# A change to a kernel

A Trainium2 kernel in raw Bass. Each change is traced through the code before it is run; then its result is given, and at the end why.

## The inputs

From the reference program:

~~~python
D_MODEL = 2048
BATCH = 1
SEQ = 256
DEPTH = 1
CHUNK = 64
Q_BLOCK = 128
MIX_WIDTH = D_MODEL
ATTN_WIDTH = MIX_WIDTH // 2
RET_WIDTH = MIX_WIDTH - ATTN_WIDTH
ATTN_HEADS = 8
HEAD_DIM = ATTN_WIDTH // ATTN_HEADS
KV_HEADS = 2
KV_WIDTH = KV_HEADS * HEAD_DIM
IDX_HEADS = 16
IDX_DIM = 64
TOPK_MAX = 256
RET_HEADS = 8
RET_DK = RET_WIDTH // RET_HEADS
RET_DV = RET_WIDTH // RET_HEADS
ROT_BASE = 10000.0
N_GROUPS = 4
EXPERTS_PER_GROUP = 8
N_EXPERTS = N_GROUPS * EXPERTS_PER_GROUP
TOP_EXPERTS = 2
EXPERT_FF = D_MODEL // 4
EPS = 1e-6
IN_SPLITS = (ATTN_WIDTH, KV_WIDTH, KV_WIDTH,
             IDX_HEADS * IDX_DIM, IDX_DIM, IDX_HEADS,
             RET_WIDTH, RET_WIDTH, RET_WIDTH, RET_WIDTH)
IN_WIDTH = sum(IN_SPLITS)
kernel_name = "hybrid_dsa_retention_hmoe"
_drawn_inputs = setup_inputs
def setup_inputs(seed: int = 0) -> dict:
    key = jax.random.key(seed)
    ks = jax.random.split(key, 16)
    f32 = jnp.float32
    def nrm(k, shape, fan_in):
        return jax.random.normal(k, shape, f32) * (fan_in ** -0.5)
    def gain(k, shape):
        return 1.0 + 0.01 * jax.random.normal(k, shape, f32)
    return {
        "x": jax.random.normal(ks[0], (BATCH, SEQ, D_MODEL), f32),
        "norm1_g": gain(ks[1], (DEPTH, D_MODEL)),
        "w_in": nrm(ks[2], (DEPTH, D_MODEL, IN_WIDTH), D_MODEL),
        "q_norm_g": gain(ks[3], (DEPTH, HEAD_DIM)),
        "k_norm_g": gain(ks[4], (DEPTH, HEAD_DIM)),
        "idx_k_ln_w": gain(ks[5], (DEPTH, IDX_DIM)),
        "idx_k_ln_b": 0.01 * jax.random.normal(ks[6], (DEPTH, IDX_DIM), f32),
        "ret_norm_g": gain(ks[7], (DEPTH, RET_WIDTH)),
        "w_out": nrm(ks[8], (DEPTH, MIX_WIDTH, D_MODEL), MIX_WIDTH),
        "norm2_g": gain(ks[9], (DEPTH, D_MODEL)),
        "w_group": nrm(ks[10], (DEPTH, D_MODEL, N_GROUPS), D_MODEL),
        "w_router": nrm(ks[11], (DEPTH, N_GROUPS, D_MODEL, EXPERTS_PER_GROUP), D_MODEL),
        "w1": nrm(ks[12], (DEPTH, N_EXPERTS, D_MODEL, EXPERT_FF), D_MODEL),
        "w3": nrm(ks[13], (DEPTH, N_EXPERTS, D_MODEL, EXPERT_FF), D_MODEL),
        "w2": nrm(ks[14], (DEPTH, N_EXPERTS, EXPERT_FF, D_MODEL), EXPERT_FF),
    }
def setup_inputs(seed=0):
    import zlib
    import numpy as np
    out = dict(_drawn_inputs(seed))
    spreads = {}
    factors = {'q_norm_g': 5.297,
     'k_norm_g': 6.074,
     'idx_k_ln_b': 4.309,
     'ret_norm_g': 4.447,
     'norm2_g': 3.047}
    for name, (base, spread) in spreads.items():
        noise = np.random.default_rng([zlib.crc32(name.encode()), seed]).standard_normal(out[name].shape)
        drawn = base * np.exp(spread * noise) if base else spread * noise
        out[name] = __import__('jax').numpy.asarray(drawn.astype(out[name].dtype))
    for name, factor in factors.items():
        out[name] = (out[name] * factor).astype(out[name].dtype)
    return out
~~~

## The kernel

This version passes the check below. Parts that the changes do not touch are left out, as marked.

~~~python
import math
from contextlib import ExitStack
import numpy as np
import concourse.bass as bass
from concourse import mybir
F32 = mybir.dt.float32
F32R = mybir.dt.float32r
I32 = mybir.dt.int32
U32 = mybir.dt.uint32
ALU = mybir.AluOpType
ACT = mybir.ActivationFunctionType
AX = mybir.AxisListType.X
P = 128
SEQ, D = 256, 2048
TH = SEQ // P
C = D // P
# ... lines 17 to 26 left out
NB = 512
# ... lines 28 to 31 left out
TEAM = P // SLOTS
PAIRS = TEAM // 2
WIDE = FF // 2
TEAMS = EXPERTS // TEAM
# ... lines 36 to 40 left out
OUT_ORDER = ([(nb, e) for half in range(2) for nb in range(2) for e in range(4 * half, 4 * half + 4)]
             + [(nb, e) for nb in range(2, OUT_BLOCKS) for e in range(BLOCK_UNITS)])
UNITS = UNITS_IN + len(OUT_ORDER)
FLAT_FREE = 65
OUT_DONE = [UNITS_IN + OUT_ORDER.index((nb, BLOCK_UNITS - 1)) + 1 for nb in range(OUT_BLOCKS)]
RAW = 4
SPLIT = 4
NARROW = UNITS - 8
X_PARTS = TH
RING, EXTRA = 8, 4
UP_CHUNKS, DOWN_CHUNKS = 4 * TEAM, 2 * TEAM
TEAM_CHUNKS = UP_CHUNKS + DOWN_CHUNKS
LAST_GROUP = TEAM_CHUNKS - TEAM
LAST_PIECES = [(0, 2, 0, 2), (0, 1, 2, 2), (1, 1, 2, 2)]
STORES = [(0, 2), (2, 1), (3, 1)]
IDENT, BEFORE, ONES, COS, SIN, REL, IOTA = 0, 128, 256, 384, 512, 640, 896
GID = IOTA + SEQ + 8
CONSTS = GID + EXPERTS
SSQ, RSTD, QKS, QKR, MU, VAR, M8, NEG, SUM, RCP, RETS, RETR, EPS_AT, SSQ2, RSTD2, SLOT_RSTD = (
# ... lines 60 to 70 stand in the diff
    return 3 if slot % 2 == 0 else 1
def first_landed(k):
    earlier = (*range(RING), *range(RING + EXTRA, k + 1))
    return 16 * sum(first_parts(i) for i in earlier if (first_slot(i) if i < RING else i % RING) == chunk_slot(k))
def chunk_landed(k):
    slot = chunk_slot(k)
    before = k // RING if slot % 2 == 0 else 0
    return 16 * (FIRST_FILLS[slot] - fills(slot) + before + 1)
def build(nc, x, norm1_g, w_in, q_norm_g, k_norm_g, idx_k_ln_w, idx_k_ln_b, ret_norm_g, w_out,
          norm2_g, w_group, w_router, w1, w3, w2, consts, out):
    ctx = ExitStack()
    with ctx:
        def sb(name, shape, dt=F32):
            return ctx.enter_context(nc.sbuf_tensor(name, shape, dt))
        def sem(name):
            return ctx.enter_context(nc.semaphore(name))
        base = (nc.sbuf_base + 31) // 32 * 32
        ring = sb("ring", [P, RING, 4096])
# ... lines 89 to 115 left out
        g2_col = sb("g2_col", [P, C])
        g2_gate = sb("g2_gate", [P, C])
        place = sb("place", [P, 4096])
        ps = ctx.enter_context(nc.psum_tensor("ps", [P, 8, 512], F32))
        proj = flat[:, :].rearrange("p (t n) -> p t n", t=TH)
        ident = const[:, IDENT:IDENT + P]
        before = const[:, BEFORE:BEFORE + P]
# ... lines 123 to 128 left out
        extra = [xs_flat, spare[0], spare[1], place[:, :]]
# ... lines 130 to 180 left out
        h_e = side_buf[:, 4096:6144].rearrange("p (c s) -> p c s", c=C)
        y_sb = side_buf[:, 0:2048]
        pick_p = const[:, COS:COS + 256].rearrange("p (t e s) -> p t e s", t=TH, e=TEAM)
# ... lines 184 to 186 left out
        hm = side_buf[:, 2816:3328]
        hm_T = side_buf[:, 3328:3840].rearrange("p (j s) -> p j s", j=J)
        def hm_lhsT(m, j):
            at = SLOTS * (2 * (m % 2) + j // 2)
            return hm_T[:, 2 * (m // 2) + j % 2, at:at + SLOTS]
        out_t = out.rearrange("b (t p) d -> p (b t) d", p=P)
        x_t = x.rearrange("b (t p) d -> p (b t) d", p=P)
        w_in_v = w_in.rearrange("l (c p) n -> p (l c) n", p=P)
        w_out_v = w_out.rearrange("l (c p) n -> p (l c) n", p=P)
        w1_v = w1.rearrange("l e (p c) f -> (l e) p (c f)", c=C)
        w3_v = w3.rearrange("l e (p c) f -> (l e) p (c f)", c=C)
        w2_v = w2.rearrange("l e (h p s) n -> (l e) h p (s n)", h=2, s=2)
        z_done = sem("z_done")
        extra_landed = [sem(f"extra_landed{i}") for i in range(EXTRA)]
        landed = [sem(f"landed{i}") for i in range(RING)]
        x_in = [sem(f"x_in{i}") for i in range(X_PARTS)]
        ident_in, const_in, g1_in, gains_in = sem("ident_in"), sem("const_in"), sem("g1_in"), sem("gains_in")
# ... lines 204 to 210 stand in the diff
        unit_used = sem("unit_used")
        z_turned = sem("z_turned")
        zT_hi_done, zT_lo_done = sem("zT_hi_done"), sem("zT_lo_done")
        zT_by_act, zT_by_dve = sem("zT_by_act"), sem("zT_by_dve")
        warmed, ssq_done, root_done, rstd_ready = sem("warmed"), sem("ssq_done"), sem("root_done"), sem("rstd_ready")
        evacuated = sem("evacuated")
        qk_ssq, qk_root, qk_done = sem("qk_ssq"), sem("qk_root"), sem("qk_done")
        qk_squared, qk_scaled = sem("qk_squared"), sem("qk_scaled")
        ik_var, ik_root = sem("ik_var"), sem("ik_root")
        eps_set = sem("eps_set")
        index_ready, rotated = sem("index_ready"), sem("rotated")
        bank_full, act_freed, dve_freed = sem("bank_full"), sem("act_freed"), sem("dve_freed")
        relu_read = sem("relu_read")
        scored, exp_done, prob_ready = sem("scored"), sem("exp_done"), sem("prob_ready")
        decay_ready, inner_ready = sem("decay_ready"), sem("inner_ready")
        ret_ssq, ret_root, ret_ready = sem("ret_ssq"), sem("ret_root"), sem("ret_ready")
        x2_done, first_half_done = sem("x2_done"), sem("first_half_done")
# ... lines 228 to 234 left out
        pick_ready, gather_done, h_e_ready = sem("pick_ready"), sem("gather_done"), sem("h_e_ready")
# ... lines 236 to 242 left out
        units = [(th, pair) for th in range(TH) for pair in range(HEADS // 2)]
        def s(*us):
            return [("s", u, "dve") for u in us]
        def a(kind, *what):
            return [(kind, w, "act") for w in what]
        uses = a("gr", 0) + a("ik", 0) + a("iq", 0, 1, 2, 3)
        uses += a("dots", *[(0, jj, par) for jj in range(2) for par in range(2)])
        uses += a("dots", *[(1, jj, par) for jj in range(4) for par in range(2)])
        uses += a("ak", 0) + a("aq", 0, 1, 2, 3) + s(0, 1) + a("pt", 0, 1) + s(2, 3)
        uses += a("o", 0, 1) + a("pt", 2, 3) + a("o", 2, 3) + s(4, 5) + a("pt", 4, 5) + s(6, 7)
        uses += a("o", 4, 5) + a("pt", 6, 7) + a("o", 6, 7)
        uses += a("rq", 0, 1, 2, 3) + a("rk", 0, 1, 2, 3)
        uses += [("rs", hh, "inner") for hh in range(HEADS)] + a("ro", 0, 1, 2, 3)
        uses += [("rt", k, "dve") for k in range(4)]
        number = {(kind, what): n for n, (kind, what, _) in enumerate(uses)}
        rt_turned = number[("rt", 3)] + 1
        def freed(n):
            who = uses[n][2]
            signal = {"act": act_freed, "dve": dve_freed, "inner": inner_ready}[who]
            return signal, sum(1 for w in uses[:n + 1] if w[2] == who)
        def bank(kind, what):
            return ps[:, 4 + number[(kind, what)] % 4, :]
        def zT_part(nb, th):
            return zT[:, nb % 2, :, th * P:(th + 1) * P]
        def block_cols(pos):
            return IN_BLOCKS[pos]
        def unit(u):
            if u >= UNITS_IN:
                nb, e = OUT_ORDER[u - UNITS_IN]
                return BLOCKS + nb, (2 * e, 2 * e + 1), NB
            pos, e = u // BLOCK_UNITS, u % BLOCK_UNITS
            return pos, (2 * e, 2 * e + 1), block_cols(pos)[1]
        def split_slot(u):
            return u % SPLIT if u < NARROW else u % 2
        def split(part, u):
            at = part[split_slot(u) // 2] + split_slot(u) % 2 * 1024
            return w_split[:, at:at + 2 * unit(u)[2]]
        def raw(u):
            n = 2 * unit(u)[2]
            at = u // 2 % RAW * 2048 + u % 2 * n
            return raw_buf[:, at:at + n]
        def width(th):
# ... lines 285 to 287 left out
        def _(sp):
            def load_x(th):
                sp.dma_start(xs[:, th, :], x_t[:, th, :]).then_inc(x_in[th], 16)
            sp.dma_start(ident, consts[:, IDENT:IDENT + P]).then_inc(ident_in, 16)
            load_x(0)
            load_x(1)
            def load(k, number, dst=None, signal=None):
                if k < UP_CHUNKS:
                    pair, up, half, m = k // 8, k // 4 % 2, k // 2 % 2, k % 2
                    expert = bass.ds(number * TEAM + 2 * pair + m, 1)
                    src = (w3_v if up else w1_v)[expert, :, half * 4096:(half + 1) * 4096]
                else:
                    half, m = (k - UP_CHUNKS) // TEAM, k % TEAM
                    src = w2_v[bass.ds(number * TEAM + m, 1), half]
                if dst is None:
                    dst, signal = ring[:, chunk_slot(k), :], landed[chunk_slot(k)]
                sp.dma_start(dst, src.rearrange("o p n -> (o p) n")).then_inc(signal, 16)
            def load_matrix(k, number):
                pair, up, m = k // 8, k // 4 % 2, k // 2 % 2
                src = (w3_v if up else w1_v)[bass.ds(number * TEAM + 2 * pair + m, 1)]
# ... lines 308 to 322 stand in the diff
                else:
                    load(k, 0, extra[k - RING][:, 0:4096], extra_landed[k - RING])
            for q in range(UNITS // 2):
                if q == 5:
                    for dst, src in ((gain_q, q_norm_g), (gain_k, k_norm_g), (ln_w, idx_k_ln_w), (ln_b, idx_k_ln_b)):
                        sp.dma_start(dst, src.partition_broadcast(P).rearrange("p l n -> p (l n)")).then_inc(gains_in, 16)
                    sp.dma_start(gr_rows[:, :], ret_norm_g.rearrange("l (h d) -> (l h) d", d=HD)).then_inc(ret_gain_in, 16)
                    sp.dma_start(const[:, P:CONSTS], consts[:, P:CONSTS]).then_inc(const_in, 16)
                if q == 40:
                    load_first(11)
                if q == 63:
                    sp.wait_ge(ret_ready, 2)
                    sp.dma_start(g2_col[:, :], norm2_g.rearrange("l (p c) -> p (l c)", c=C)).then_inc(g2_in, 16)
                    sp.dma_start(g2_gate[:, :].rearrange("p (q c) -> p q c", q=4),
                                 norm2_g.rearrange("l (q p c) -> p (l q) c", q=4, c=4)).then_inc(g2_in, 16)
                    sp.dma_start(stage_g.rearrange("p (q n) -> p q n", q=4),
                                 w_group.rearrange("l (q p c) g -> p (l q) (c g)", q=4, c=4)).then_inc(router_in, 16)
# ... lines 340 to 342 left out
                if q >= RAW:
                    sp.wait_ge(lo_done, 2 * (q - RAW) + 2)
                at = raw_buf[:, q % RAW * 2048:(q % RAW + 1) * 2048]
                if 2 * q >= UNITS_IN:
                    nb, e = OUT_ORDER[2 * q - UNITS_IN]
                    src, c, col, n = w_out_v, 2 * e, nb * NB, NB
                else:
                    col, n = block_cols(q // 4)
                    src, c = w_in_v, q % 4 * 4
                if q == 0:
                    sp.dma_start(at[:, 0:2 * n].rearrange("p (c n) -> p c n", c=2),
                                 src[:, c:c + 2, col:col + n]).then_inc(raw_first, 16)
                    sp.dma_start(at[:, 2 * n:4 * n].rearrange("p (c n) -> p c n", c=2),
                                 src[:, c + 2:c + 4, col:col + n]).then_inc(raw_landed[0], 16)
                else:
                    sp.dma_start(at[:, 0:4 * n].rearrange("p (c n) -> p c n", c=4),
                                 src[:, c:c + 4, col:col + n]).then_inc(raw_landed[q % RAW], 16)
# ... lines 360 to 366 stand in the diff
                    load_matrix(k, number)
            def team(it, number):
                matrices(it, number)
                for k in range(UP_CHUNKS, TEAM_CHUNKS):
                    sp.wait_ge(ring_used, it * TEAM_CHUNKS + (k - RING + 1))
                    load(k, number)
            def last_team(it):
                matrices(it, TEAMS - 1)
                for k in range(UP_CHUNKS, LAST_GROUP):
                    sp.wait_ge(ring_used, it * TEAM_CHUNKS + (k - RING + 1))
                    load(k, TEAMS - 1)
                for i, (j, rows, n, count) in enumerate(LAST_PIECES):
                    for m in range(TEAM):
                        k = LAST_GROUP + m
                        if i == 0:
                            sp.wait_ge(ring_used, it * TEAM_CHUNKS + (k - RING + 1))
                        src = w2_v[(TEAMS - 1) * TEAM + m, 1].rearrange("p (s n) -> p s n", s=2)
                        dst = ring[:, chunk_slot(k), :].rearrange("p (s n) -> p s n", s=2)
                        cols = slice(n * NB, (n + count) * NB)
                        sp.dma_start(dst[:, j:j + rows, cols], src[:, j:j + rows, cols]).then_inc(piece_in[i], 16)
                for n, count in STORES:
                    sp.wait_ge(added, it * 8 + (16 + TH * (n + count)))
                    cols = slice(n * NB, (n + count) * NB)
                    sp.dma_start(out_t[:, :, cols], xs[:, :, cols]).then_inc(stored, 16)
            def load_residual_place(cols):
                src = w1_v[2, :, 0:4096].rearrange("p (t n) -> p t n", t=TH)
                sp.dma_start(xs[:, :, cols], src[:, :, cols]).then_inc(extra_landed[0], 16)
            sp.wait_ge(z_done, OUT_BLOCKS)
            sp.wait_ge(z_turned, 8 + OUT_BLOCKS)
            sp.wait_ge(ssq_done, TH + OUT_BLOCKS)
            load_residual_place(slice(0, D // 2))
            sp.wait_ge(unit_used, NARROW)
            load_first(9)
# ... lines 400 to 434 stand in the diff
            with sp.Fori(1, TEAMS - 1) as it:
                team(it, it)
            sp.wait_ge(flag_ready, 1)
            over = sp.value_load(flag[0:1, 0:1], min_val=0, max_val=1)
            with sp.If(over > 0):
                team(TEAMS - 1, TEAMS - 1)
                with sp.Fori(1, PASSES - 1) as pass_:
                    with sp.Fori(0, TEAMS) as number:
                        team(pass_ * TEAMS + number, number)
                with sp.Fori(0, TEAMS - 1) as number:
                    team(number + (PASSES - 1) * TEAMS, number)
                last_team(PASSES * TEAMS - 1)
            with sp.Else():
                last_team(TEAMS - 1)
            sp.wait_ge(stored, 16 * len(STORES))
        @block.gpsimd
        def _(pool):
# ... lines 452 to 480 left out
            pool.wait_ge(ring_used, 3 * TEAM)
# ... lines 482 to 485 left out
        def _(act):
            def norm_root(dst, src, n, signal):
                nc.scalar.activation(dst, src, ACT.Sqrt, bias=st[:, EPS_AT:EPS_AT + 1], scale=1.0 / n).then_inc(signal, 1)
# ... lines 489 to 494 left out
            def round_z(k):
                act.wait_ge(z_turned, k + 1)
                for c in (2 * k, 2 * k + 1):
                    nc.scalar.activation(zhi(c), ps[:, k, c % 2 * 256:(c % 2 + 1) * 256],
                                         ACT.Copy, scale=g_col[:, c:c + 1]).then_inc(zT_hi_done, 1)
# ... lines 500 to 502 left out
            def round_unit(u):
# ... lines 504 to 509 left out
                elif u >= SPLIT:
                    act.wait_ge(unit_used, u - SPLIT + 1)
                nc.scalar.copy(split(W_HI, u), raw(u)).then_inc(hi_done, 1)
            def evacuate(pos):
                col, n = block_cols(pos)
                act.wait_ge(unit_used, BLOCK_UNITS * (pos + 1))
                for th in range(TH):
                    nc.scalar.activation(proj[:, th, col:col + n], ps[:, 2 * (pos % 2) + th, 0:n],
                                         ACT.Silu if col >= RG else ACT.Copy,
                                         scale=st[:, RSTD + th:RSTD + th + 1]).then_inc(evacuated, 1)
            def take(kind, what, dst, extra=None, func=None):
                act.wait_ge(bank_full, number[(kind, what)] + 1)
                if extra is not None:
                    act.wait_ge(*extra)
                src = bank(kind, what)
                src = src[:, 0:dst.shape[-1]] if len(dst.shape) == 2 else src
                if func is None:
                    nc.scalar.copy(dst, src).then_inc(act_freed, 1)
                else:
                    nc.scalar.activation(dst, src, func).then_inc(act_freed, 1)
# ... lines 530 to 555 left out
            def decays(*hs):
                for hh in hs:
                    if hh >= 4:
                        act.wait_ge(inner_ready, hh - 3)
                    nc.scalar.activation(decay[:, hh % 4, :], const[:, REL:REL + 256], ACT.Exp,
                                         scale=LOG_GAMMA[hh]).then_inc(decay_ready, 1)
            def square_x2(nb):
                for th in range(TH):
                    act.wait_ge(x2_done, 2 * nb + th + 1)
                    i = 2 * nb + th
                    if nb < OUT_BLOCKS - 2:
                        src, dst = xs[:, th, nb * NB:(nb + 1) * NB], half_buf[:, nb * 1024:nb * 1024 + NB]
                    else:
                        act.wait_ge(z_done, 2 * nb + th + 1)
                        src = z_block(th, nb)
                        dst = side_buf[:, 4096:4096 + NB].rearrange("p (c i) -> p c i", c=C)
                    nc.scalar.activation(dst, src, ACT.Square,
# ... lines 573 to 579 left out
            for u in range(UNITS):
# ... lines 581 to 674 left out
                if u == 120:
                    for k in range(4):
                        act.wait_ge(bank_full, number[("rt", k)] + 1)
                        for h in (2 * k, 2 * k + 1):
                            c = HEADS + h
                            nc.scalar.activation(zhi(c), bank("rt", k)[:, h % 2 * 256:(h % 2 + 1) * 256],
                                                 ACT.Copy, scale=gr_col[:, h:h + 1]).then_inc(rt_hi, 1)
                for nb in range(OUT_BLOCKS - 1):
                    if u == OUT_DONE[nb] + 4 and nb < OUT_BLOCKS - 2:
                        square_x2(nb)
                    if u == OUT_DONE[nb] + 6:
                        copy_zT(nb)
            act.wait_ge(logits_turned, 1)
            nc.scalar.copy(turned_logits, ps[:, 5, 128:128 + SEQ]).then_inc(turned_read, 1)
            copy_zT(OUT_BLOCKS - 1)
            act.wait_ge(unit_used, UNITS)
            square_x2(OUT_BLOCKS - 2)
            square_x2(OUT_BLOCKS - 1)
# ... lines 693 to 708 stand in the diff
                                     accum_out=small[:, th, 1:2]).then_inc(g_expd, 1)
# ... lines 710 to 716 stand in the diff
            slot_rstd(0)
            def activate(it):
                act.wait_ge(slot_rstd_ready, it + 1)
                act.wait_ge(ring_used, it * TEAM_CHUNKS + UP_CHUNKS)
                for a in range(PAIRS):
                    cols = slice(a * WIDE, (a + 1) * WIDE)
                    nc.scalar.activation(e_sb[:, cols], ps[:, 0, cols], ACT.Silu,
                                         scale=st[:, SLOT_RSTD + a:SLOT_RSTD + a + 1]).then_inc(silu_done, 1)
            def turned(it, more=True):
                act.wait_ge(hm_turned, it + 1)
                if more:
                    slot_rstd(it + 1)
                nc.scalar.copy(hm_T.rearrange("p j s -> p (j s)"), ps[:, 2, :]).then_inc(hm_T_ready, 1)
                act.wait_ge(gate_turned, it + 2)
                nc.scalar.copy(gate_T, ps[:, 3, 0:2 * P]).then_inc(gate_T_ready, 1)
            def team(it):
                activate(it)
                gathered(it + 1)
                turned(it)
                act.wait_ge(ring_used, it * TEAM_CHUNKS + TEAM_CHUNKS)
# ... lines 737 to 755 left out
        def _(v):
# ... lines 757 to 998 left out
            def top(th, a, src):
                n = mark(V.max(top8[:, th, a, :], src))
                v.wait_ge(dve_order, n)
                seen[th] = mark(V.max_index(idx8[:, th, a, :], top8[:, th, a, :], src))
# ... lines 1003 to 1040 left out
            def slots(src, g):
                pass_, number = (g >> 3) & (PASSES - 1), g & (TEAMS - 1)
                it = iota1[:, bass.ds(pass_ * SLOTS, SLOTS)].unsqueeze(1).unsqueeze(1).broadcast_to([P, TH, TEAM, SLOTS])
                col = src[:, :, bass.ds(number * TEAM, TEAM)].unsqueeze(3).broadcast_to([P, TH, TEAM, SLOTS])
                return it, col
            def pick_tokens(g):
                it, col = slots(posm, g)
                V.tensor_tensor(pick_p, col, it, ALU.is_equal).then_inc(pick_ready, 1)
# ... lines 1049 to 1077 left out
            def team(it, more=True, scattering=True):
# ... lines 1079 to 1083 left out
                v.wait_ge(gather_done, it * 4 + 4)
# ... lines 1085 to 1122 left out
        def _(pe):
            mm = nc.tensor.matmul
            def turn_x(k, th):
                if k == 7 and th == 0:
                    pe.wait_ge(g_ready, 1)
                for cc in range(2):
                    c = 2 * k + cc
                    last = nc.tensor.transpose(ps[:, k, (2 * cc + th) * P:(2 * cc + th + 1) * P],
# ... lines 1131 to 1134 left out
            for n in (NB, NB, NB // 2):
                mm(ps[:, 6, 0:n], half_buf[:, 0:P], half_buf[:, 0:n], start=True, stop=True)
# ... lines 1137 to 1146 left out
            def project_first():
# ... lines 1148 to 1152 left out
                for c, th, t in part:
                    mm(ps[:, th, 0:n], zhi(c)[:, t], wh[c], start=(c == 0), stop=False)
                for c, th, t in part:
                    mm(ps[:, th, 0:n], zlo(c)[:, t], wh[c], start=False, stop=False)
                pe.wait_ge(lo_done, 1)
                for c, th, t in part:
                    last = mm(ps[:, th, 0:n], zhi(c)[:, t], wl[c], start=False, stop=False)
                last.then_inc(unit_used, 1)
            def project(u):
                pos, chunks, n = unit(u)
                if pos == 0:
                    pe.wait_ge(zT_lo_done, max(4, 2 * u + 2))
                elif u % BLOCK_UNITS == 0:
                    if 1 < pos < BLOCKS:
                        pe.wait_ge(evacuated, TH * (pos - 1))
                if u >= UNITS_IN:
                    nb = pos - BLOCKS
                    if chunks[0] == 0:
# ... lines 1171 to 1174 left out
                    if chunks[0] < HEADS:
                        pe.wait_ge(mix_lo, chunks[0] // 2 + 1)
                    else:
                        k = (chunks[0] - HEADS) // 2
                        pe.wait_ge(*freed(number[("rt", k)]))
                pe.wait_ge(lo_done, u + 1)
                order = [(c, th) for c in chunks for th in range(TH)]
                if u == UNITS - 1:
                    order = [(c, th) for th in range(TH) for c in chunks]
                for c, th in order:
                    i = c - chunks[0]
# ... lines 1186 to 1189 left out
                    mm(b, zhi(c)[:, t], wh, start=(c == 0), stop=False)
                    mm(b, zhi(c)[:, t], wl, start=False, stop=False)
                    last = mm(b, zlo(c)[:, t], wh, start=False, stop=(c == C - 1))
# ... lines 1193 to 1208 left out
            def dots(th, *jjs):
                w = width(th)
                per = NB // w
                for jj in jjs:
                    pe.wait_ge(*freed(number[("iq", (per * jj + per - 1) // 2)]))
                    banks = [fill("dots", (th, jj, par)) for par in range(2)]
                    for i in range(per):
                        for par in range(2):
                            rows = slice(ID * par, ID * par + ID)
                            last = mm(banks[par][:, i * w:(i + 1) * w], iqT[rows, per * jj + i, th * P:(th + 1) * P],
                                      ikT[rows, 0:w], start=True, stop=True)
                    last.then_inc(bank_full, 2)
            def scores(*us):
                for u in us:
# ... lines 1223 to 1225 left out
                    for k in range(2):
                        last = mm(b[:, k * 256:k * 256 + width(th)], aqT[:, 2 * pr + k, th * P:(th + 1) * P],
# ... lines 1228 to 1239 left out
            def attend(*us):
                for u in us:
# ... lines 1242 to 1244 left out
                    for k in range(2):
                        for sh in range(th + 1):
                            i = k * (th + 1) + sh
                            last = mm(b[:, k * P:(k + 1) * P], proj[:, sh, AV + (pr // 2) * HD:AV + (pr // 2 + 1) * HD],
                                      p_t[u % 2][:, i * P:(i + 1) * P], start=(sh == 0), stop=(sh == th))
                    last.then_inc(bank_full, 1)
            def ret_scores(*hs):
                for hh in hs:
                    b = fill("rs", hh)
                    mm(b[:, 0:256], rkT[:, hh, 0:P], rqT[:, hh, :], start=True, stop=True)
                    mm(b[:, 256:384], rkT[:, hh, P:2 * P], rqT[:, hh, P:2 * P], start=True, stop=True).then_inc(bank_full, 1)
            def retain(*ks):
                for k in ks:
                    b = fill("ro", k)
                    pe.wait_ge(inner_ready, 2 * k + 2)
                    for i in range(2):
                        s_h = inner[:, 2 * k + i, :]
                        rv = [proj[:, th, RV + (2 * k + i) * HD:RV + (2 * k + i + 1) * HD] for th in range(TH)]
                        mm(b[:, i * 256:i * 256 + P], s_h[:, 0:P], rv[0], start=True, stop=True)
                        mm(b[:, i * 256 + P:i * 256 + 2 * P], s_h[:, P:2 * P], rv[0], start=True, stop=False)
                        last = mm(b[:, i * 256 + P:i * 256 + 2 * P], s_h[:, 2 * P:3 * P], rv[1], start=False, stop=True)
                    last.then_inc(bank_full, 1)
            def turn_z2(nb):
                for th in range(TH):
# ... lines 1269 to 1271 left out
                    for cc in range(4):
                        rows = xs[:, th, nb * NB:(nb + 1) * NB].rearrange("p (q c) -> p c q", c=4)[:, cc, :]
                        last = nc.tensor.transpose(ps[:, 6 + th, cc * P:(cc + 1) * P], rows, ident)
# ... lines 1275 to 1281 left out
            def early_logits(nb):
# ... lines 1283 to 1285 left out
                for cc in range(4):
                    c, g = 4 * nb + cc, cc % 2
                    last = mm(ps[64 * g:64 * (g + 1), 5, 128:128 + SEQ], gates_wide(c), zT[:, nb % 2, cc, :],
# ... lines 1289 to 1291 left out
            def turn_logits():
                pe.wait_ge(turned_read, 1)
                for th in range(TH):
                    mm(ps[:, 4 + th, 0:GATES], turned_logits[:, th * P:(th + 1) * P], halves_sum[:, :], start=True, stop=False)
            def last_logits(nb):
                for th in range(TH):
                    pe.wait_ge(zT_copied, 2 * nb + th + 1)
                    for cc in range(4):
                        last = mm(ps[:, 4 + th, 0:GATES], zT[:, nb % 2, cc, th * P:(th + 1) * P], gates(4 * nb + cc),
                                  start=False, stop=(cc == 3))
# ... lines 1302 to 1368 left out
                    pe.wait_ge(*freed(number[("rk", 3)]))
                    ret_scores(0, 1, 2, 3)
                if u == 101:
                    ret_scores(4, 5, 6, 7)
                if u == 106:
                    retain(0, 1, 2, 3)
            def unused(n):
                mm(ps[:, 0, 0:n], ident, const[:, 0:n], start=True, stop=True)
            turn_logits()
            turn_z2(OUT_BLOCKS - 1)
            pe.wait_ge(x2_done, TH * (OUT_BLOCKS - 1))
            unused(256)
            last_logits(OUT_BLOCKS - 1)
            for _ in range(3):
                mm(ps[:, 0, :], ident, const[:, 0:NB], start=True, stop=True)
            pe.wait_ge(sel_ready, 1)
            mm(ps[:, 1, 0:2 * EXPERTS], before, sel.rearrange("p t e -> p (t e)"), start=True, stop=False)
# ... lines 1386 to 1392 stand in the diff
                        for h in range(2):
                            part = slice(SLOTS * (2 * (m % 2) + h), SLOTS * (2 * (m % 2) + h + 1))
                            for th in range(TH):
                                mm(ps[part, 7, m // 2:m // 2 + 1], pick_p[:, th, m, :], st[:, RSTD2 + th:RSTD2 + th + 1],
                                   start=(th == 0), stop=(th == TH - 1))
                for c in range(4 * j, 4 * j + 4):
# ... lines 1399 to 1404 stand in the diff
                pe.wait_ge(gate_T_ready, it + 1)
                for s in range(8):
                    if s >= 2:
                        pe.wait_ge(added, it * 8 + (8 + s - 1))
                    th, n = s // 4, s % 4
                    mm(ps[:, 3 - s % 2, :], gate_T[:, th * P:(th + 1) * P], y_sb[:, n * NB:(n + 1) * NB],
                       start=True, stop=True).then_inc(scattered, 1)
            def landed_first(k):
                if k < RING:
                    pe.wait_ge(landed[first_slot(k)], 16 * first_parts(k))
                    return ring[:, first_slot(k), :]
                if k < RING + EXTRA:
                    pe.wait_ge(extra_landed[k - RING], 16 * {RING: 3, RING + 2: 2}.get(k, 1))
                    return extra[k - RING][:, 0:4096]
                pe.wait_ge(landed[chunk_slot(k)], first_landed(k))
                return ring[:, chunk_slot(k), :]
# ... lines 1421 to 1436 stand in the diff
                        for h in range(2):
                            part = slice(SLOTS * (2 * m + h), SLOTS * (2 * m + h + 1))
# ... lines 1439 to 1448 stand in the diff
                for up_ in range(2):
                    for half in range(2):
                        up(it, 0, up_, half)
                scatter(it)
                for up_ in range(2):
                    for half in range(2):
                        up(it, 1, up_, half)
            def turn_hm(it):
                pe.wait_ge(hm_ready, it + 1)
                for j in range(J):
                    last = nc.tensor.transpose(ps[:, 2, j * P:(j + 1) * P], hm[:, j * P:(j + 1) * P], ident)
                last.then_inc(hm_turned, 1)
            def turn_gate(it):
                pe.wait_ge(gate_ready, it + 1)
                for th in range(TH):
                    last = nc.tensor.transpose(ps[:, 3, th * P:(th + 1) * P],
                                               gate_p[:, th].rearrange("p e s -> p (e s)"), ident)
                last.then_inc(gate_turned, 1)
            def down(it, halves):
                for half in halves:
                    ks = [UP_CHUNKS + TEAM * half + m for m in range(TEAM)]
                    w = [landed_now(it, k) for k in ks]
                    for j in (2 * half, 2 * half + 1):
                        for n in range(4):
                            for m in range(TEAM):
                                part = slice(SLOTS * m, SLOTS * (m + 1))
                                last = mm(ps[part, 4 + n, :], hm_lhsT(m, j),
                                          w[m][:, j % 2 * D + n * NB:j % 2 * D + (n + 1) * NB],
                                          start=(j == 0), stop=(j == J - 1))
                    last.then_inc(ring_used, TEAM)
# ... lines 1479 to 1494 stand in the diff
                pe.wait_ge(added, it * 8 + 24)
            def between(it):
                pe.wait_ge(pick_ready, it + 2)
                for j in range(4):
                    pe.wait_ge(h_e_ready, it * 4 + (j + 3))
                    gather(it + 1, j)
                pe.wait_ge(h_e_ready, it * 4 + 7)
                turn_hm(it)
                pe.wait_ge(h_e_ready, it * 4 + 8)
                turn_gate(it)
                pe.wait_ge(hm_T_ready, it + 1)
                down(it, range(2))
            def last_down(it):
                turn_hm(it)
                turn_gate(it)
                pe.wait_ge(hm_T_ready, it + 1)
                down(it, (0,))
                pe.wait_ge(gate_T_ready, it + 2)
                def piece(i):
                    j0, rows, n0, count = LAST_PIECES[i]
                    pe.wait_ge(piece_in[i], 16 * TEAM)
                    for n in range(n0, n0 + count):
                        for j in range(j0, j0 + rows):
                            for m in range(TEAM):
                                part = slice(SLOTS * m, SLOTS * (m + 1))
                                at = j * D + n * NB
                                last = mm(ps[part, 4 + n, :], hm_lhsT(m, 2 + j),
                                          ring[:, chunk_slot(LAST_GROUP + m), at:at + NB], start=False, stop=(j == 1))
                        if j0 + rows == 2:
                            last.then_inc(y_whole, 1)
                def scatter_block(n):
                    pe.wait_ge(y_ready, it * 4 + (4 + n + 1))
                    for th in range(TH):
# ... lines 1528 to 1530 left out
                        mm(ps[:, 3 - s % 2, :], gate_T[:, th * P:(th + 1) * P], y_sb[:, n * NB:(n + 1) * NB],
# ... lines 1532 to 1558 left out
    for th in range(TH):
# ... lines 1560 to 1580 left out
~~~

## The check

Each version is built for the chip and then run in the instruction-level simulator with its race detector on. The run must end, and the outputs must be finite and agree with the reference within bounds. A version can fail by a data race, a semaphore race, a deadlock, NaN or inf, wrong values, a read of memory that it has not written, or a refusal by the build. The simulator fills memory that was never written with NaN and refuses most reads of bytes that still belong to an earlier tile.

## Change 1, to the kernel above

~~~diff
--- before.py
+++ after.py
@@ -60,11 +60,11 @@
     0, 2, 4, 24, 44, 48, 52, 68, 84, 100, 116, 132, 148, 150, 158, 160)
 LOG_GAMMA = [math.log1p(-2.0 ** (-5 - h)) for h in range(HEADS)]
 def first_slot(k):
-    return (k + EXTRA) % RING
+    return (4, 5, 0, 1, 6, 7, 2, 3)[k]
 def chunk_slot(k):
     return k % RING
 def first_parts(k):
-    return 2 if k < 4 or k in (RING + EXTRA, RING + EXTRA + 1) else 1
+    return {0: 2, 1: 2, 4: 2, 5: 2, RING + EXTRA: 3, RING + EXTRA + 1: 3}.get(k, 1)
 FIRST_FILLS = [sum(first_parts(k) for k in (*range(RING), *range(RING + EXTRA, TEAM_CHUNKS))
                    if (first_slot(k) if k < RING else k % RING) == slot) for slot in range(RING)]
 def fills(slot):
@@ -204,7 +204,8 @@
         g_turned, g_ready = sem("g_turned"), sem("g_ready")
         ret_gain_in, g2_in, router_in = sem("ret_gain_in"), sem("g2_in"), sem("router_in")
         stored = sem("stored")
-        ring_used, first_half_used = sem("ring_used"), sem("first_half_used")
+        ring_used, first_part_used = sem("ring_used"), sem("first_part_used")
+        first_gathered, first_evacuated = sem("first_gathered"), sem("first_evacuated")
         raw_first, ones_set = sem("raw_first"), sem("ones_set")
         raw_landed = [sem(f"raw_landed{i}") for i in range(RAW)]
         hi_done, lo_done = sem("hi_done"), sem("lo_done")
@@ -308,15 +309,15 @@
                 slot = chunk_slot(k)
                 sp.dma_start(ring[:, slot:slot + 2, :].rearrange("p a n -> p (a n)"),
                              src.rearrange("o p n -> (o p) n")).then_inc(landed[slot], 16)
-            def load_half(k, i, dst, signal):
+            def load_part(k, a, b, dst, signal):
                 pair, up, half, m = k // 8, k // 4 % 2, k // 2 % 2, k % 2
-                src = (w3_v if up else w1_v)[2 * pair + m, :, half * 4096 + i * 2048:half * 4096 + (i + 1) * 2048]
-                sp.dma_start(dst[:, i * 2048:(i + 1) * 2048], src).then_inc(signal, 16)
+                src = (w3_v if up else w1_v)[2 * pair + m, :, half * 4096 + a:half * 4096 + b]
+                sp.dma_start(dst[:, a:b], src).then_inc(signal, 16)
             def load_first_half(k, i):
                 if k < RING:
-                    load_half(k, i, ring[:, first_slot(k), :], landed[first_slot(k)])
+                    load_part(k, i * 2048, (i + 1) * 2048, ring[:, first_slot(k), :], landed[first_slot(k)])
                 else:
-                    load_half(k, i, extra[k - RING], extra_landed[k - RING])
+                    load_part(k, i * 2048, (i + 1) * 2048, extra[k - RING], extra_landed[k - RING])
             def load_first(k):
                 if k < RING:
                     load(k, 0, ring[:, first_slot(k), :], landed[first_slot(k)])
@@ -360,7 +361,7 @@
                 if q == FLAT_FREE:
                     sp.wait_ge(bank_full, rt_turned)
                 if FLAT_FREE <= q < FLAT_FREE + 4:
-                    load_first((q - FLAT_FREE - EXTRA) % RING)
+                    load_first((2, 3, 6, 7)[q - FLAT_FREE])
             def matrices(it, number):
                 for k in range(0, UP_CHUNKS, 2):
                     sp.wait_ge(ring_used, it * TEAM_CHUNKS + (k + 1 - RING + 1))
@@ -400,35 +401,35 @@
             sp.wait_ge(lo_done, UNITS - 6)
             load_first_half(0, 0)
             sp.wait_ge(unit_used, UNITS - 6)
-            load_first_half(2, 0)
+            load_first_half(4, 0)
             sp.wait_ge(lo_done, UNITS - 4)
             load_first_half(0, 1)
             sp.wait_ge(unit_used, UNITS - 4)
-            load_first_half(2, 1)
+            load_first_half(4, 1)
             sp.wait_ge(z_done, 2 * 3)
             sp.wait_ge(z_turned, 8 + 2 * 3)
             load_residual_place(slice(D // 2, 3 * NB))
             sp.wait_ge(lo_done, UNITS - 2)
             load_first_half(1, 0)
             sp.wait_ge(unit_used, UNITS - 2)
-            load_first_half(3, 0)
+            load_first_half(5, 0)
             sp.wait_ge(lo_done, UNITS)
             load_first_half(1, 1)
             sp.wait_ge(unit_used, UNITS)
-            load_first_half(3, 1)
+            load_first_half(5, 1)
             load_first_half(10, 0)
             sp.wait_ge(z_turned, 8 + 2 * OUT_BLOCKS)
             sp.wait_ge(z_done, 2 * OUT_BLOCKS)
             load_residual_place(slice(3 * NB, D))
             sp.wait_ge(logits_done, TH)
             load_first_half(10, 1)
-            for i in range(2):
-                if i == 0:
-                    sp.wait_ge(first_half_used, 1)
+            for a, b in ((0, 1024), (1024, 2048), (2048, 4096)):
+                if b <= 2048:
+                    sp.wait_ge(first_part_used, b // 1024)
                 else:
                     sp.wait_ge(ring_used, 2)
                 for k in (RING + EXTRA, RING + EXTRA + 1):
-                    load_half(k, i, ring[:, chunk_slot(k), :], landed[chunk_slot(k)])
+                    load_part(k, a, b, ring[:, chunk_slot(k), :], landed[chunk_slot(k)])
             for k in range(RING + EXTRA + 2, TEAM_CHUNKS):
                 sp.wait_ge(ring_used, k - RING + 1 if k >= 2 * RING + EXTRA else k - RING - EXTRA + 1)
                 load(k, 0)
@@ -693,16 +694,26 @@
             nc.scalar.activation(st[:, RSTD:RSTD + 1], st[:, EPS_AT:EPS_AT + 1], ACT.Sqrt).then_inc(warmed, 1)
             act.wait_ge(rstd_ready, 2)
             norm_root(st[:, RSTD2:RSTD2 + TH], st[:, RSTD2:RSTD2 + TH], D, root_done)
-            def gathered(g, js=range(4)):
-                for j in js:
+            def gathered(g):
+                for j in range(4):
                     act.wait_ge(gather_done, g * 4 + (j + 1))
                     for cc in range(4):
                         c = 4 * j + cc
                         last = nc.scalar.activation(h_e[:, c, :], ps[:, 2 + j % 2, cc * P:(cc + 1) * P], ACT.Copy,
                                                     scale=g2_col[:, c:c + 1])
                     last.then_inc(h_e_ready, 1)
+            def first_evacuations(js):
+                for j in js:
+                    for cc in range(4):
+                        c = 4 * j + cc
+                        if cc < 3:
+                            act.wait_ge(first_gathered, 3 * j + cc + 1)
+                        else:
+                            act.wait_ge(gather_done, j + 1)
+                        nc.scalar.activation(h_e[:, c, :], ps[:, 2 + j % 2, cc * P:(cc + 1) * P], ACT.Copy,
+                                             scale=g2_col[:, c:c + 1]).then_inc(first_evacuated if cc < 3 else h_e_ready, 1)
             act.wait_ge(g2_in, 32)
-            gathered(0, (0, 1))
+            first_evacuations((0, 1))
             act.wait_ge(bias_ready, TH)
             for th in range(TH):
                 nc.scalar.activation(g_exp[:, th, :], g_in[:, th, :], ACT.Exp, bias=small[:, th, 0:1],
@@ -710,7 +721,7 @@
             for th in range(TH):
                 nc.scalar.activation(small[:, th, 3:4], top8[:, th, 1, 1:2], ACT.Exp, bias=small[:, th, 2:3],
                                      scale=st[:, RSTD2 + th:RSTD2 + th + 1]).then_inc(e_expd, 1)
-            gathered(0, (2, 3))
+            first_evacuations((2, 3))
             def slot_rstd(it):
                 act.wait_ge(gather_done, it * 4 + 4)
                 nc.scalar.copy(st[:, SLOT_RSTD:SLOT_RSTD + PAIRS], ps[:, 7, 0:PAIRS]).then_inc(slot_rstd_ready, 1)
@@ -1386,7 +1397,7 @@
             mm(ps[:, 1, EXPERTS:2 * EXPERTS], ones, sel[:, 0, :], start=False, stop=True).then_inc(ranks_done, 1)
             mm(ps[:, 6, 0:EXPERTS], ones, sel[:, 0, :], start=True, stop=False)
             mm(ps[:, 6, 0:EXPERTS], ones, sel[:, 1, :], start=False, stop=True).then_inc(totals_done, 1)
-            def gather(g, j):
+            def gather(g, j, first=False):
                 if j == 3:
                     pe.wait_ge(rstd_ready, 3)
                     for m in range(TEAM):
@@ -1399,6 +1410,8 @@
                     for th in range(TH):
                         last = mm(ps[:, 2 + j % 2, (c % 4) * P:(c % 4 + 1) * P], z[:, th, c * P:(c + 1) * P],
                                   pick_p[:, th].rearrange("p e s -> p (e s)"), start=(th == 0), stop=(th == TH - 1))
+                    if first and c % 4 < 3:
+                        last.then_inc(first_gathered, 1)
                 last.then_inc(gather_done, 1)
             def scatter(it):
                 pe.wait_ge(y_ready, it * 4 + 4)
@@ -1421,16 +1434,20 @@
             def landed_now(it, k):
                 pe.wait_ge(landed[chunk_slot(k)], it * (16 * fills(chunk_slot(k))) + chunk_landed(k))
                 return ring[:, chunk_slot(k), :]
-            def up(it, pair, up, half, here=None):
+            def up(it, pair, up, half, here=None, chunks=range(8)):
                 if here:
                     w = [here(8 * pair + 4 * up + 2 * half + m) for m in range(2)]
                 elif half == 0:
                     w = [landed_now(it, 8 * pair + 4 * up + 2 * m) for m in range(2)]
                 else:
                     w = [ring[:, chunk_slot(8 * pair + 4 * up + 2 * m + 1), :] for m in range(2)]
-                for cc in range(8):
+                for cc in chunks:
                     c = 8 * half + cc
-                    if pair == up == 0 and cc % 4 == 0:
+                    if here and pair == up == 0 and c % 4 < 3:
+                        pe.wait_ge(first_evacuated, 3 * (c // 4) + c % 4 + 1)
+                    elif here and pair == up == 0:
+                        pe.wait_ge(h_e_ready, c // 4 + 1)
+                    elif pair == up == 0 and cc % 4 == 0:
                         pe.wait_ge(h_e_ready, it * 4 + (c // 4 + 1))
                     for m in range(2):
                         slots = slice(SLOTS * (2 * pair + m), SLOTS * (2 * pair + m + 1))
@@ -1439,10 +1456,12 @@
                             last = mm(ps[part, up, pair * WIDE:(pair + 1) * WIDE], h_e[:, c, slots],
                                       w[m][:, cc * NB + h * WIDE:cc * NB + (h + 1) * WIDE],
                                       start=(c == 0), stop=(c == C - 1))
-                    if here and pair == up == half == 0 and cc == 3:
-                        last.then_inc(first_half_used, 1)
-                if here:
+                    if here and pair == up == half == 0 and cc in (1, 3):
+                        last.then_inc(first_part_used, 1)
+                if here and chunks[-1] == 7:
                     last.then_inc(ring_used, 2)
+                elif here:
+                    pass
                 elif half == 1:
                     last.then_inc(ring_used, 4)
             def ups(it):
@@ -1479,16 +1498,19 @@
             def first_team():
                 pe.wait_ge(pick_ready, 1)
                 pe.wait_ge(z_done, TH * OUT_BLOCKS)
-                for j in range(2):
-                    gather(0, j)
-                up(0, 0, 0, 0, landed_first)
+                gather(0, 0, True)
+                up(0, 0, 0, 0, landed_first, range(4))
+                gather(0, 1, True)
+                up(0, 0, 0, 0, landed_first, range(4, 8))
+                up(0, 0, 1, 0, landed_first)
                 for j in (2, 3):
                     pe.wait_ge(h_e_ready, j - 1)
-                    gather(0, j)
+                    gather(0, j, True)
                 up(0, 0, 0, 1, landed_first)
-                for pair, up_ in ((0, 1), (1, 0), (1, 1)):
+                up(0, 0, 1, 1, landed_first)
+                for up_ in range(2):
                     for half in range(2):
-                        up(0, pair, up_, half, landed_first)
+                        up(0, 1, up_, half, landed_first)
             def turn_over(it):
                 between(it)
                 ups(it + 1)
~~~

### Trace

1. Hunks in order.
- `first_slot`: chunks 0..7 go to ring slots 4,5,0,1,6,7,2,3. `first_parts`: 2 for k=0,1,4,5 and 3 for k=12,13. This feeds `FIRST_FILLS`, `first_landed` and `chunk_landed`.
- Semaphores: `first_part_used` replaces `first_half_used`; `first_gathered` and `first_evacuated` are new.
- `load_part(k,a,b)` replaces `load_half`, with free column ranges.
- At q=65..68 SP loads chunks 2,3,6,7 (slots 0,1,2,3) instead of 4..7.
- The half loads take chunks 4,5 (slots 6,7) instead of 2,3.
- Chunks 12,13 (slots 4,5) load in three parts, behind `first_part_used` 1, 2 and `ring_used` 2.
- ACT: `gathered` loses `js`; `first_evacuations` reads `ps[:, 2 + j % 2]` one 128-column piece at a time and writes `h_e`.
- PE `gather`: increments `first_gathered` after each of the first three pieces.
- PE `up`: `chunks` argument, per-column waits, changed `ring_used` condition.
- `first_team`: new order of gathers and ups.

2. Is each ring slot filled at the same moment as before? Old: q=65..68 loaded `(q-65-4)%8` = 4,5,6,7 into slots `(k+4)%8` = 0,1,2,3. New: chunks 2,3,6,7 map to slots 0,1,2,3. Old halves: chunks 0,1 in slots 4,5, chunks 2,3 in slots 6,7. New: chunks 0,1 in slots 4,5, chunks 4,5 in slots 6,7. The same slots sit behind the same waits, so whatever aliases the ring is freed as before.

3. Do the `landed` counts match? `landed_first(k)` waits for `16 * first_parts(k)`: 32 for chunks 0,1,4,5, each loaded by two DMAs, and 16 for 2,3,6,7, each loaded by one. For k=12, slot 4: `first_landed` sums chunk 0 (2) and chunk 12 (3), giving 80. SP issues five DMAs on `landed[4]` up to there, so 80 is the full count. For k=14, slot 6: chunk 4 (2) plus 1 gives 48, three DMAs. Could 32 on slot 4 be met by a later part? Chunk 12's first part follows `first_part_used` 1, which follows PE's wait for 32. The repeated wait in the second `up` call (`range(4, 8)`) asks 32 again on the same engine and is already met.

4. Are slots 4,5 overwritten only after their reads? Matmul cc reads `w[m][:, cc*512 : (cc+1)*512]`. `first_part_used` reaches 1 after cc=1 (columns 0..1023 read), and part (0,1024) waits `1024 // 1024` = 1. It reaches 2 after cc=3, and part (1024,2048) waits 2. Part (2048,4096) waits `ring_used` 2, given at the end of `range(4, 8)` since `chunks[-1] == 7`. The first call ends at cc=3 and takes `elif here: pass`. The Trainium skill, "PSUM — Partial Sum Buffer", states that matmuls start and complete in program order, so the increment on the last matmul covers the earlier ones.

5. Does `ring_used` still release the right slots? New consumption: chunks (0,1) give 2, (4,5) give 4, (2,3) give 6, (6,7) give 8, in slots (4,5), (6,7), (0,1), (2,3). SP waits `k - 11` for k=14..19: chunks 14,15 (slots 6,7) need 3,4, met at 4; chunks 16,17 (slots 0,1) need 5,6, met at 6; chunks 18,19 (slots 2,3) need 7,8, met at 8. The total is still eight increments of 2, so 16.

6. Are the accumulation groups intact? `up=0` writes bank 0 and `up=1` bank 1. The group in bank 0 opens at c=0 and continues at c=4..7 and c=8..15. Between them come gathers in banks 2, 3 and 7 and the `start=True` of `up(0,0,1,0)` in bank 1. No second start lands in bank 0 before c=15. `up(0,0,1,0)` reads `h_e[:, 0:8]` without waits of its own, but PE has by then waited `first_evacuated` 1..3, `h_e_ready` 1, `first_evacuated` 4..6, `h_e_ready` 2. For c=8..15 the waits are 7,8,9, `h_e_ready` 3, then 10,11,12, `h_e_ready` 4. ACT gives 12 and 4 in total.

7. Is there a cycle? PE `gather(0,0)` waits on nothing new, ACT follows it, PE's `up` follows ACT. `gather(0,1)` comes after c=3, and ACT's j=1 waits `first_gathered` 4..6 and `gather_done` 2, which it supplies. `gather(0,3)` waits `h_e_ready` 2 and `rstd_ready` 3 as in the old code. Chunks 4,5 are now needed earlier, but their loads wait only for `unit_used`, finished before `first_team`. The DVE lines producing `bias_ready` are left out. The printed waits form no cycle.

8. Each increment's instruction. In `gather`, `first_gathered` goes on `last` for c%4 < 3 and `gather_done` on the matmul of c%4 = 3, so no matmul carries two. In `up`, the cc=3 matmul carries `first_part_used` only. Each Copy carries one increment. ScalarE reading PSUM and writing SBUF is legal.

9. Does ACT read a PSUM bank while PE writes it? PE, j=0, issues eight matmuls into `ps[:, 2, (c % 4) * P:(c % 4 + 1) * P]` for c=0..3, th=0,1, with no wait between them. Each output has 128 partitions, since `pick_p[:, th]` and `z[:, th, c*P:(c+1)*P]` give 128 by 128, so all four quadrants of bank 2 are written. After the second matmul, `first_gathered` becomes 1. ACT, cc=0: `act.wait_ge(first_gathered, 3 * j + cc + 1)` asks for 1, then reads `ps[:, 2, 0:128]` on all partitions. The six remaining matmuls write columns 128..511 of the same bank.

10. Does any other wait close it? ACT's earlier waits (`g2_in`, `rstd_ready`) say nothing of these matmuls. PE does not wait for `first_evacuated` between c=0 and c=1; that wait appears first in `up`, after the whole gather. So the read of columns 0..127 is unordered against the writes for c=1,2,3. The old `gathered` waited `gather_done`, placed after the last matmul of the bank; that guard now covers only cc=3. The Trainium skill, "PSUM — Partial Sum Buffer", states that a TensorE write and a ScalarE read on one bank and quadrant collide even at disjoint columns, and that guards must go by bank and quadrant, not by address. The same pair recurs at cc=1,2, at j=1 in bank 3 (`first_gathered` 4 against c=5..7), and at j=2,3.

11. Weighing. Slot mapping, landing counts, ring release, accumulation flags and `h_e` waits all close on printed lines. The one open fault is the ScalarE read of bank 2 after `first_gathered` reaches 1, unordered against PE's writes to the rest of bank 2. The missing order holds on every schedule, and it is met at the first evacuation of `first_team`, ahead of any other changed path that could go wrong later. The bytes are disjoint, so the forecast rests on the bank rule: a PSUM bank conflict, reported as a data race.

Verdict before the run: it fails with a data race (chance of passing: 12 in 100).

### Result

The version failed with a data race.

~~~text
PsumBankConflict: PSUM bank conflict (core 0): Activation READ(ps) and the earlier PE WRITE(ps) both use PSUM bank 2, partitions 0-31, and nothing orders them: the earlier instruction is PE instruction #2057 and engine Activation is only synchronized with PE instructions through #2051.
Prior Instruction I-5284 :  PE Matmult out=[dt.float32@ps_set+1408:[[4096, 128], [1, 128]]] in=[dt.float32@const_set+512:[[1192, 128], [1, 128]], dt.float32@buf_a_set+2432:[[4096, 128], [1, 128]]] start_tensor_calc=False stop_tensor_calc=True tile_size=(128, 128) tile_position=(0, 0)  update:S[gather_done]++1
Current Instruction I-1602 : ACT Activation wait:S[first_gathered]>=1 out=[dt.float32@side_buf_set+4096:[[8192, 128], [1, 128]]] in=[dt.float32@ps_set+1024:[[4096, 128], [1, 128]], 0, dt.float32@g2_col_set:[[16, 128], [1, 1]], 0] func=ActivationFunctionType.Copy  update:S[first_evacuated]++1
~~~

## Trying a fix

Step 9 found this: I-1602 is the `cc` = 0 read behind `first_gathered` 1 (`ps+1024`); I-5284 is the c = 3 write (`ps+1408`), PE #2057 against #2051. Each bank's first read needs `gather_done`; `first_gathered` then guards nothing, and `first_evacuated` stays.

~~~diff
--- before.py
+++ after.py
@@ -206,5 +206,5 @@
         stored = sem("stored")
         ring_used, first_part_used = sem("ring_used"), sem("first_part_used")
-        first_gathered, first_evacuated = sem("first_gathered"), sem("first_evacuated")
+        first_evacuated = sem("first_evacuated")
         raw_first, ones_set = sem("raw_first"), sem("ones_set")
         raw_landed = [sem(f"raw_landed{i}") for i in range(RAW)]
@@ -707,7 +707,5 @@
                     for cc in range(4):
                         c = 4 * j + cc
-                        if cc < 3:
-                            act.wait_ge(first_gathered, 3 * j + cc + 1)
-                        else:
+                        if cc == 0:
                             act.wait_ge(gather_done, j + 1)
                         nc.scalar.activation(h_e[:, c, :], ps[:, 2 + j % 2, cc * P:(cc + 1) * P], ACT.Copy,
@@ -1398,5 +1396,5 @@
             mm(ps[:, 6, 0:EXPERTS], ones, sel[:, 0, :], start=True, stop=False)
             mm(ps[:, 6, 0:EXPERTS], ones, sel[:, 1, :], start=False, stop=True).then_inc(totals_done, 1)
-            def gather(g, j, first=False):
+            def gather(g, j):
                 if j == 3:
                     pe.wait_ge(rstd_ready, 3)
@@ -1411,6 +1409,4 @@
                         last = mm(ps[:, 2 + j % 2, (c % 4) * P:(c % 4 + 1) * P], z[:, th, c * P:(c + 1) * P],
                                   pick_p[:, th].rearrange("p e s -> p (e s)"), start=(th == 0), stop=(th == TH - 1))
-                    if first and c % 4 < 3:
-                        last.then_inc(first_gathered, 1)
                 last.then_inc(gather_done, 1)
             def scatter(it):
@@ -1499,12 +1495,12 @@
                 pe.wait_ge(pick_ready, 1)
                 pe.wait_ge(z_done, TH * OUT_BLOCKS)
-                gather(0, 0, True)
+                gather(0, 0)
                 up(0, 0, 0, 0, landed_first, range(4))
-                gather(0, 1, True)
+                gather(0, 1)
                 up(0, 0, 0, 0, landed_first, range(4, 8))
                 up(0, 0, 1, 0, landed_first)
                 for j in (2, 3):
                     pe.wait_ge(h_e_ready, j - 1)
-                    gather(0, j, True)
+                    gather(0, j)
                 up(0, 0, 0, 1, landed_first)
                 up(0, 0, 1, 1, landed_first)
~~~

`gather_done` sits on the last matmul of each bank, so all four reads of a bank follow all its writes; the next gather into that bank already waits for `h_e_ready`. `first_evacuated` still reaches 12 and `h_e_ready` 4, and PE emits each gather before the waits on its evacuations, so no cycle appears. The remaining risk is a second fault behind the early use of bank 1 or the left-out DVE lines. Chance of passing: 88 in 100.

The patched version passed the check.

The pass confirms that the first read of each bank, held by `gather_done`, follows the bank's matmuls; the patched version was not run on a chip. The patch cures the fault: the order it adds is what reads of a shared bank need. It gives up the overlap of evacuation and gather within one bank and removes `first_gathered`. The per-column `first_evacuated` waits remain. No hunk was tested alone.

## Why change 1 failed

The rule is that of the Trainium skill, "PSUM — Partial Sum Buffer": two engines that use one bank and quadrant at the same time collide even at disjoint columns. Before the change, `gathered` waited for `gather_done`, raised after the bank's last matmul, ahead of any read. A chip could be harmed: by the same page an overlap raises `PSUM_COLLISION` and the reader mostly gets wrong data (not run).

The trace in hindsight. Steps 9 and 10 decided it, and the message bears them out. It also bears out the bank rule on which step 11 rests: the columns of the two instructions are disjoint.

Step 7 is false in "their loads wait only for `unit_used`": in SP's order they also follow waits on `lo_done`, `z_done`, `z_turned` and `ssq_done`. Its finding of no cycle stands.

Step 2 rested on left-out aliasing lines, step 7 on left-out `bias_ready` lines, steps 5 and 9 on left-out constants; the message confirms step 9's 128 partitions. The recurrences named in step 10, at cc=1,2 and at j=1..3, were not reported separately; the patched version orders them by the same wait on `gather_done`.

To carry over. When a PSUM evacuation is signalled piece by piece instead of once per bank, check which bank and quadrants the matmuls after each increment write. Accesses by any two of TensorE, ScalarE and VectorE to the same bank and quadrant must be ordered, reads included, whatever the columns.
